# Gated mixing, two attention blocks and a product-key expert layer

A Trainium2 kernel in Tile, and a series of changes to it. Each change is traced through the code, then its result is given.

The kernel carries 256 tokens of width 1024 through `block_a`, `block_b`, `block_c` and `peer`. Weights stream through SBUF tiles and are split into `hi` and `lo` float32r parts, and `mm3` adds three TensorE products per step into PSUM. Eight PSUM banks are shared by tag: four `mm`, three `tr` and one `o`. Work queued with `defer`, `bg` and `ada_units` is issued between weight units by `tick`, so attention and the modulation vectors interleave with the projections. Tile records each tile's reads and writes, assigns slots and places the semaphore waits.

## The inputs

The reference program's inputs, by name, type and shape:

~~~text
x: float32 [1, 256, 1024]
a_norm_g: float32 [1, 1024]
a_w_in: float32 [1, 1024, 6144]
a_ln_g: float32 [1, 2048]
a_ln_b: float32 [1, 2048]
a_ws: float32 [1, 16, 128, 128]
a_bs: float32 [1, 16, 128]
a_w_out: float32 [1, 2048, 1024]
kv_norm_g: float32 [1024]
w_kv: float32 [1024, 256]
b_kv: float32 [256]
b_norm_g: float32 [1, 1024]
b_w_in: float32 [1, 1024, 2048]
b_bq: float32 [1, 1024]
b_sinks: float32 [1, 16]
b_w_out: float32 [1, 1024, 1024]
final_norm_g: float32 [1024]
c_2: float32 [1, 1024]
ada_w_2: float32 [1, 1024, 6144]
ada_b_2: float32 [1, 6144]
norm1_g_2: float32 [1, 1024]
w_in_2: float32 [1, 1024, 3072]
na_rpb_2: float32 [1, 8, 15, 31]
out_norm_na_g_2: float32 [1, 512]
out_norm_dil_g_2: float32 [1, 512]
w_out_2: float32 [1, 1024, 1024]
norm2_g_2: float32 [1, 1024]
peer_wq_2: float32 [1, 1024, 2048]
peer_subkeys_2: float32 [1, 2, 128, 128]
peer_u_2: float32 [1, 16384, 1024]
peer_v_2: float32 [1, 16384, 1024]
final_g_2: float32 [1024]
~~~

## The kernel

This version passes the check below. Parts that the changes do not touch are left out, as marked.

~~~python
import math
from contextlib import ExitStack
import numpy as np
import concourse.bass as bass
import concourse.tile as tile
from concourse import mybir
from concourse._compat import with_exitstack
from concourse.masks import make_identity
import concourse._compat as _compat
def _warn_once_fixed(msg, *args, **kwargs):
    pass
_compat.warn_once_per_call_stack = _warn_once_fixed
_compat.log.warn_once_per_call_stack = _warn_once_fixed
try:
    import concourse.bass as _b
    _b.log.warn_once_per_call_stack = _warn_once_fixed
except Exception:
    pass
F32 = mybir.dt.float32
BF16 = mybir.dt.bfloat16
F32R = mybir.dt.float32r
I32 = mybir.dt.int32
U32 = mybir.dt.uint32
AF = mybir.ActivationFunctionType
OP = mybir.AluOpType
AX = mybir.AxisListType
PSUM = bass.MemoryType.PSUM
DRAM = bass.MemoryType.DRAM
P = 128
S = 256
D = 1024
NT = 2
EPS_A = 1e-5
EPS_B = 1e-6
RT_D = 1.0 / 32.0
BIG = 1e30
V_AN, V_KVN, V_BN, V_OG, V_C, V_BS, NV = 0, 8, 16, 24, 32, 40, 56
class Model:
    def __init__(self, ctx, tc, a, out):
        self.ctx, self.tc, self.nc, self.a, self.out = ctx, tc, tc.nc, a, out
        nc = self.nc
        self.C = ctx.enter_context(tc.tile_pool(name="const", bufs=1))
        self.SM = ctx.enter_context(tc.tile_pool(name="small", bufs=2))
        self.ST = ctx.enter_context(tc.tile_pool(name="stream", bufs=1))
        self.HP = ctx.enter_context(tc.tile_pool(name="hT", bufs=1))
        self.PP = ctx.enter_context(tc.tile_pool(name="psum", bufs=4, space=PSUM))
        self.DR = ctx.enter_context(tc.tile_pool(name="dram", bufs=1, space=DRAM))
# ... lines 48 to 58 left out
    POOL_B = 14
# ... lines 60 to 62 left out
    WARM = (11, 8, 4, 4)
    ENG_D = 15
    ENG_BO, ENG_C, ENG_CO = (15, 15), (15, 15, 15, 15, 15, 15), (15, 15)
    WQ_A, WQ_B = 4, 8
    def plan(self, units):
# ... lines 68 to 72 left out
        new = lambda pool, j: tuple(pool.tile([P, 1024], F32R, name=f"{x}{j}") for x in ("hi", "lo"))
# ... lines 74 to 77 left out
    def more_pairs(self, pool, n):
        for j in range(n):
            pair = tuple(pool.tile([P, 1024], F32R, name=f"{x}x{j}") for x in ("hi", "lo"))
            self.free.append((pair, "once"))
    def load_to(self, n):
        while self.loaded < min(n, len(self.units)):
            src, na = self.units[self.loaded][:2]
            raw = self.ST.tile([P, 1024], F32, name="raw", tag="raw", bufs=self.RB)
            self.nc.sync.dma_start(raw.rearrange("p (a b) -> p a b", a=na), src)
            self.raws[self.loaded] = raw
            self.loaded += 1
    def pair_for(self, i):
        if i == len(self.units) - 1:
            return tuple(self.PV.tile([P, 1024], F32R, name=n, tag=n, bufs=1) for n in ("hi", "lo")), "once"
        for j, (pair, kind) in enumerate(self.free):
            if kind != "deep" or self.units[i][4]:
                return self.free.pop(j)
        return None
# ... lines 96 to 121 left out
    def ahead(self, base):
        for i in sorted(self.held):
            if i < base:
                pair, kind = self.held.pop(i)
                if kind != "once":
                    self.free.append((pair, kind))
        self.split_upto(len(self.units) - (0 if base >= len(self.units) - self.HB - 1 else 1))
    def thaw(self):
        for f in self.later:
            f()
        self.frozen, self.later = False, []
        self.ahead(0)
    def next_unit(self):
        i = self.taken
        self.taken += 1
        self.ahead(i)
        return self.pairs.pop(i)
    def take(self, n):
        i = self.taken
        self.taken += n
        self.ahead(i)
        assert self.split_to >= i + n
        return [self.pairs.pop(i + j) for j in range(n)], lambda j: self.ahead(i + j + 1)
    def defer(self, n, fn):
        self.due.append((self.clock + n, fn))
    def tick(self):
# ... lines 148 to 160 left out
        self.ada_credit += self.ada_rate
        if self.ada_credit >= 1 and not self.ada_wait:
            self.ada_credit -= 1
            if self.ada_units:
                self.ada_units.pop(0)()
    def drain_bg(self):
        while self.bg:
            assert self.bg[0]() is not False
            self.bg.pop(0)
    def drain_due(self):
        due, self.due = sorted(self.due, key=lambda q: q[0]), []
        for _, f in due:
            f()
    def warm(self, n):
        ps = self.o_tile()
        for _ in range(n):
            self.nc.tensor.matmul(ps[:, :384], self.spin[:, :P], self.spin, start=True, stop=True)
    def constants(self):
        nc, C, a = self.nc, self.C, self.a
        self.spin = C.tile([P, 384], BF16, name="spin")
        nc.vector.memset(self.spin, 1.0)
        self.warm(self.WARM[0])
        self.vec = C.tile([P, NV], F32, name="vec")
# ... lines 184 to 190 left out
        self.ident = C.tile([P, P], F32, name="ident")
        make_identity(nc, self.ident)
        self.ones = C.tile([P, P], F32R, name="ones")
        nc.vector.memset(self.ones.bitcast(F32), 1.0)
        self.mhalf = C.tile([P, 4], F32, name="mhalf")
        nc.gpsimd.memset(self.mhalf, -0.5)
        self.iota = C.tile([P, P], F32, name="iota")
        nc.gpsimd.iota(self.iota, pattern=[[1, P]], base=0, channel_multiplier=0,
                       allow_small_or_imprecise_dtypes=True)
    def rows(self, pool, name, n, tag=None):
        t = pool.tile([P, n], F32, name=name, tag=tag or name)
        src = self.a[name]
        self.nc.gpsimd.dma_start(t, bass.AP(tensor=src.tensor, offset=src.offset, ap=[[0, P], [1, n]]))
        return t
    def rstd(self, ss, n, eps):
        nc = self.nc
        m = ss.shape[1]
        v = self.SM.tile([P, m], F32, name="rs_v", tag=f"rs_v{m}")
        nc.gpsimd.tensor_scalar(v, ss, 1.0 / n, eps, op0=OP.mult, op1=OP.add)
        r = self.SM.tile([P, m], F32, name="rs_r", tag=f"rs_r{m}", bufs=4)
        nc.gpsimd.tensor_tensor(r, v, self.mhalf[:, :m], op=OP.pow)
        return r
    def rstd_of(self, s0, s1, eps):
        nc = self.nc
        m = s0.shape[1]
        v = self.SM.tile([P, m], F32, name="rs_v", tag=f"rs_v{m}")
        nc.vector.scalar_tensor_tensor(v, s0, eps, s1, op0=OP.add, op1=OP.add)
        r = self.SM.tile([P, m], F32, name="rs_r", tag=f"rs_r{m}", bufs=4)
        nc.gpsimd.tensor_tensor(r, v, self.mhalf[:, :m], op=OP.pow)
        return r
    def rstd2(self, s2, eps1, eps2):
        nc = self.nc
        m = self.SM.tile([P, 2], F32, name="rs_m", tag="rs_m")
# ... lines 224 to 226 left out
        r = self.SM.tile([P, 2], F32, name="rs_r12", tag="rs_r12", bufs=4)
        nc.gpsimd.tensor_tensor(r, m, self.mhalf[:, :2], op=OP.pow)
        return r[:, 0:1], r[:, 1:2]
    def sumsq(self, src, out_col, scale=1.0):
        nc = self.nc
        junk = self.SM.tile([P, src.shape[1]], BF16, name="junk", tag="junk", bufs=1)
        nc.scalar.activation(junk, src, AF.Square, scale=scale, accum_out=out_col)
    def transposes(self, src, kts, dst, scale=None, src_k0=0, bank=None):
        nc = self.nc
        hi, lo = dst
        def turn(k):
            ps = (bank or self.tr_tile)().rearrange("p (a b) -> p a b", a=2)
            for j in range(2):
                for t in range(NT):
                    kk = k + j - src_k0
                    nc.tensor.transpose(ps[:, j, t * P:(t + 1) * P], src[:, t, kk * P:(kk + 1) * P], self.ident)
            return ps
        if scale is None:
            for k in kts[::2]:
                ps = turn(k)
                nc.scalar.activation(hi[:, k:k + 2], ps, AF.Copy)
                nc.vector.tensor_tensor(lo[:, k:k + 2], ps, hi[:, k:k + 2].bitcast(F32), op=OP.subtract)
            return
        for k0 in kts[::4]:
            both = [(k, turn(k)) for k in (k0, k0 + 2)]
            for j in range(2):
                for k, ps in both:
                    sc = scale[:, k + j:k + j + 1]
                    nc.scalar.activation(hi[:, k + j], ps[:, j], AF.Copy, scale=sc)
                    nc.vector.scalar_tensor_tensor(lo[:, k + j], ps[:, j], sc, hi[:, k + j].bitcast(F32),
                                                   op0=OP.mult, op1=OP.subtract)
    def transposes_tok(self, src, t, dst):
        nc = self.nc
        hi, lo = dst
# ... lines 261 to 269 left out
    def modulate(self, dst, r, shift):
        for n in range(2):
            ns = slice(n * 512, (n + 1) * 512)
            self.nc.vector.scalar_tensor_tensor(dst[:, ns], dst[:, ns], r, shift[:, ns], op0=OP.mult, op1=OP.add)
    def mm3(self, out, l, r, start, stop, shared=False):
        nc = self.nc
        nc.tensor.matmul(out, l[0], r[0], start=start, stop=False, skip_group_check=shared)
        nc.tensor.matmul(out, l[0], r[1], start=False, stop=False, skip_group_check=shared)
        nc.tensor.matmul(out, l[1], r[0], start=False, stop=stop, skip_group_check=shared)
    def mm_tile(self):
        return self.PP.tile([P, 512], F32, name="mm", tag="mm")
    def tr_tile(self):
        return self.PP.tile([P, 512], F32, name="tr", tag="tr", bufs=3)
    def o_tile(self):
        return self.PP.tile([P, 512], F32, name="o", tag="o", bufs=1)
# ... lines 285 to 297 left out
    def gemm_by_tile(self, hT, parts, first, after, hold=False):
# ... lines 299 to 321 left out
        used(q - 1)
    def wunits(self, w, col, k0=0, nk=8, per=2, width=512, scale=None, eng="dve"):
        res = []
        for u in range(nk // per):
            r0 = (k0 + u * per) * P
            res.append((w[r0:r0 + per * P, col:col + width].rearrange("(k p) n -> p k n", p=P), per,
                        None if scale is None else scale + k0 + u * per,
                        eng if isinstance(eng, str) else ("pool", "dve")[eng >> u & 1], True))
        return res
    def u_eng(self, b):
        return "pool" if b < self.POOL_B else "dve"
    def all_units(self, phases="abcd"):
        a, u = self.a, []
# ... lines 335 to 342 left out
        if "b" in phases:
            u += self.wunits(a["b_w_in"], 0, scale=V_BN)
            u += self.wunits(a["w_kv"], 0, per=4, width=256, scale=V_KVN)
            for c in range(1, 4):
                u += self.wunits(a["b_w_in"], c * 512, scale=V_BN)
            for k0 in (0, 4):
                for n in range(2):
# ... lines 350 to 356 left out
        if "d" in phases:
            u += self.wunits(a["wq_n"], 0, eng=self.ENG_D)
            for b in range(4, 16):
                u.append((a["wq"][b - 4].rearrange("p (k c) -> p k c", k=8), 8, None, "dve" if self.WQ_A <= b < self.WQ_B else "pool", False))
            for b in range(P):
                u.append((a["u"][b].rearrange("p (k c) -> p k c", k=8), 8, None, self.u_eng(b), False))
# ... lines 363 to 365 left out
    def ada_plan(self, silu=True):
        nc = self.nc
        self.silu_c = self.C.tile([P, 8], F32, name="silu_c")
        nc.scalar.activation(self.silu_c, self.vec[:, V_C:V_C + 8], AF.Silu)
        self.mods = {}
    def ada_pieces(self, pieces, tile, gtiles, pair=None):
        nc, a, sc = self.nc, self.a, self.silu_c
        raw, acc, bias = {}, {}, {}
        seq = [(pc, k) for pc in pieces for k in range(8)]
        def load(pc, k):
            raw[pc, k] = tile("ada", 2)
            nc.gpsimd.dma_start(raw[pc, k], a["ada_w"][k * P:(k + 1) * P, pc * 1024:(pc + 1) * 1024])
        def step(i):
            pc, k = seq[i]
            row = lambda n: bass.AP(tensor=a[n].tensor, offset=a[n].offset + (pc * D if n == "ada_b" else 0),
                                    ap=[[0, P], [1, D]])
            if k == 0:
                load(pc, 0)
                if pc in (1, 4):
                    nc.gpsimd.dma_start(gtiles[pc], row("norm1_g" if pc == 1 else "norm2_g"))
            if k == 5 and pc not in (2, 4):
                bias[pc] = tile("ada_b", 1) if pc == 5 else gtiles[2 if pc < 2 else 4]
                nc.gpsimd.dma_start(bias[pc], row("ada_b"))
            if k < 7:
                load(pc, k + 1)
            r = raw.pop((pc, k))
            if k == 0:
                acc[pc] = tile("ada_acc", 1)
                nc.vector.tensor_scalar(acc[pc], r, sc[:, 0:1], None, op0=OP.mult)
            else:
                nc.vector.scalar_tensor_tensor(acc[pc], r, sc[:, k:k + 1], acc[pc], op0=OP.mult, op1=OP.add)
            if k == 7:
                self.ada_wait = True
                self.defer(self.ADA_F, lambda: finish(pc))
        def finish(pc):
            hi = lo = None
            if pair:
                hi, lo = pair()
                nc.scalar.activation(hi, acc[pc], AF.Copy)
                nc.gpsimd.tensor_tensor(lo, acc[pc], hi.bitcast(F32), op=OP.subtract)
            if pc not in bias:
                bias[pc] = tile("ada_acc", 1) if pair else tile("ada", 2)
                src = a["ada_b"]
                nc.gpsimd.dma_start(bias[pc], bass.AP(tensor=src.tensor, offset=src.offset + pc * D, ap=[[0, P], [1, D]]))
            self.defer(self.ADA_L if pair or pc == 4 else 0, lambda: product(pc, hi, lo, bias.pop(pc)))
        def product(pc, hi, lo, bias):
            g = gtiles[pc]
            for n in range(2):
                ns = slice(n * 512, (n + 1) * 512)
                ps = self.tr_tile()
                if hi is None:
                    nc.tensor.matmul(ps, self.ones.bitcast(F32), acc[pc][:, ns], start=True, stop=True)
                else:
                    nc.tensor.matmul(ps, self.ones, hi[:, ns], start=True, stop=False)
                    nc.tensor.matmul(ps, self.ones, lo[:, ns], start=False, stop=True)
                if pc in (1, 4):
                    nc.vector.scalar_tensor_tensor(bias[:, ns], ps, 1.0, bias[:, ns], op0=OP.add, op1=OP.add)
                    nc.vector.tensor_tensor(g[:, ns], g[:, ns], bias[:, ns], op=OP.mult)
                else:
                    nc.vector.tensor_tensor(g[:, ns], ps, bias[:, ns], op=OP.add)
            self.mods[pc] = g
            self.ada_wait = False
        return [lambda i=i: step(i) for i in range(len(seq))]
    def block_a(self):
        nc, a = self.nc, self.a
        ctx = ExitStack()
        PA = ctx.enter_context(self.tc.tile_pool(name="pa", bufs=1))
        h, hT = self.h, self.hT
        self.load_to(self.RB)
        wsT = PA.tile([P, 16, P], F32, name="wsT")
        ln_g = PA.tile([P, 2048], F32, name="a_ln_g")
        ln_b = PA.tile([P, 2048], F32, name="a_ln_b")
        def late_loads():
            for t, n in ((ln_g, "a_ln_g"), (ln_b, "a_ln_b")):
                nc.gpsimd.dma_start(t, bass.AP(tensor=a[n].tensor, offset=a[n].offset, ap=[[0, P], [1, 2048]]))
            nc.gpsimd.dma_start(wsT, a["wsT"])
            nc.gpsimd.affine_select(wsT, wsT, pattern=[[0, 16], [1, P]], compare_op=OP.is_ge, fill=0.0,
                                    base=0, channel_multiplier=-1)
        self.defer(4, late_loads)
        self.ada_plan()
        tile = lambda n, b, t=F32: PA.tile([P, 1024], t, name=n, tag=n, bufs=b)
        pair = lambda: (tile("ada", 2, F32R), tile("ada", 2, F32R))
        self.gt = [self.G12.tile([P, D], F32, name=f"mod{i}") for i in range(3)]
        self.ada_units = self.ada_pieces((0, 1, 2), tile, dict(enumerate(self.gt)), pair)
        self.defer(8, lambda: setattr(self, "ada_rate", 0.5))
        self.transposes(h, list(range(self.T0)), hT, scale=self.vec[:, V_AN:V_AN + 8])
        self.warm(self.WARM[1])
        self.split_upto(1)
        self.transposes(h, list(range(self.T0, 8)), hT, scale=self.vec[:, V_AN:V_AN + 8])
        ss = self.SM.tile([P, NT], F32, name="ss", tag="ss")
        rsd = {}
        def stats_x():
            for t in range(NT):
                self.sumsq(h[:, t], ss[:, t:t + 1])
            rsd[0] = self.rstd(ss, D, EPS_A)
        self.defer(2, stats_x)
        v = PA.tile([P, NT, 2048], F32, name="v")
        stats = PA.tile([P, NT, 4, 6], F32, name="stats")
# ... lines 464 to 470 left out
        mv = PA.tile([P, NT, 2], F32, name="mv")
# ... lines 472 to 474 left out
        nmr = PA.tile([P, NT], F32, name="nmr")
        nc.vector.scalar_tensor_tensor(nmr, mv[:, :, 0], -1.0, lr, op0=OP.mult, op1=OP.mult)
        def ln_apply(c):
            cs = slice(c * 512, (c + 1) * 512)
            for t in range(NT):
                nc.scalar.activation(v[:, t, cs], v[:, t, cs], AF.Identity, scale=lr[:, t:t + 1], bias=nmr[:, t:t + 1])
            nc.vector.tensor_tensor(v[:, :, cs], v[:, :, cs], ln_g[:, None, cs].to_broadcast([P, NT, 512]), op=OP.mult)
            nc.vector.tensor_tensor(v[:, :, cs], v[:, :, cs], ln_b[:, None, cs].to_broadcast([P, NT, 512]), op=OP.add)
        ug = PA.tile([P, NT, 2048], F32, name="ug")
        yT = (PA.tile([P, 16, S], F32R, name="yThi"), PA.tile([P, 16, S], F32R, name="yTlo"))
# ... lines 485 to 499 left out
        for c in range(4):
            self.defer(2, lambda c=c: ln_apply(c))
            ps = self.gemm(hT)
            sg = PA.tile([P, NT, 512], F32, name="sg", tag="sg", bufs=2)
# ... lines 504 to 511 left out
        self.ssb = self.SM.tile([P, 2, NT], F32, name="ssb", tag="ssb", bufs=1)
# ... lines 513 to 521 left out
    def attn(self, pool, items, qT, kT, v, bias, sink, osink, ready=lambda: True):
        nc = self.nc
        st = {}
        def score(i):
# ... lines 526 to 528 left out
            pe = pool.tile([P, 512], F32, name="pe", tag="pe", bufs=3)
            key = "sum", tt, heads[0] // 8
            if key not in st:
                st[key] = pool.tile([P, 2, 8], F32, name="den", tag="den", bufs=3)
                st["min", key] = self.SM.tile([P, 8], F32, name="nm", tag="nm", bufs=3), []
# ... lines 534 to 538 left out
            for j, hd in enumerate(heads):
                js = slice(j * nk, (j + 1) * nk)
                s = pool.tile([P, nk], F32, name="sc", tag="sc", bufs=4)
# ... lines 542 to 552 left out
        def tr(i):
# ... lines 554 to 560 left out
            pT = pool.tile([P, 512], F32, name="pT", tag="pT", bufs=2)
# ... lines 562 to 566 left out
        def ov(i):
            tt, heads, kt = items[i]
            pT = st.pop(i)
            grp = heads[0] // 8
            if ("o", tt, grp) not in st:
                st["o", tt, grp] = self.o_tile()
            o = st["o", tt, grp]
            for j, hd in enumerate(heads):
                for q, kk in enumerate(kt):
                    c = j * len(kt) + q
                    nc.tensor.matmul(o[:, (hd % 8) * 64:(hd % 8 + 1) * 64], pT[:, c * P:(c + 1) * P], v(hd, kk),
                                     start=q == 0, stop=q == len(kt) - 1)
            if heads[-1] % 8 == 7:
                osink(tt, grp, st.pop(("o", tt, grp)), st.pop(("sum", tt, grp)))
        n = len(items)
        for i in range(n + 3):
            if i < n:
# ... lines 584 to 586 left out
            if 0 <= i - 3 < n:
                self.bg.append(lambda i=i: ov(i - 3) if ready() else False)
    def block_b(self):
        nc, a = self.nc, self.a
        ctx = ExitStack()
        PB = ctx.enter_context(self.tc.tile_pool(name="pb", bufs=1))
# ... lines 593 to 595 left out
        AT = sub.enter_context(self.tc.tile_pool(name="ab", bufs=1))
        r1 = AT.tile([P, 512], F32, name="r1")
        r2 = AT.tile([P, 512], F32, name="r2")
        b_bq = self.rows(PB, "b_bq", 1024)
        b_kv = self.rows(PB, "b_kv", 256)
        rope = PB.tile([P, NT, 128], F32, name="rope")
        nc.gpsimd.dma_start(rope, a["rope"].rearrange("(t p) d -> p t d", p=P))
        nsink = self.rows(PB, "b_sinks", 16)
        mask = PB.tile([P, S], F32, name="mask")
        nc.gpsimd.memset(mask, 0.0)
        nc.gpsimd.affine_select(mask[:, :P], mask[:, :P], pattern=[[1, P]], compare_op=OP.is_gt, fill=BIG,
                                base=0, channel_multiplier=-1)
        nc.gpsimd.affine_select(mask[:, P:], mask[:, P:], pattern=[[-1, P]], compare_op=OP.is_ge, fill=BIG,
                                base=0, channel_multiplier=1)
        self.bias_tables(AT)
        fng = self.rows(PB, "final_norm_g", 1024)
        self.defer(5, lambda: nc.vector.tensor_scalar(nsink, nsink, -1.0, None, op0=OP.mult))
        q = PB.tile([P, NT, 1024], F32, name="q")
        qT = PB.tile([P, 8, S], F32, name="qT")
        kv = PB.tile([P, NT, 256], F32, name="kv")
        kd = PB.tile([P, NT, 2, 2, 64], F32, name="kd")
        kT = PB.tile([P, 2, 2, S], F32, name="kT")
        nc.gpsimd.memset(kT, 0.0)
        def rotate(src, t, nh, dsts):
            w = nh * 64
            x = src.rearrange("p (h d) -> p h d", d=64)
            u1, u2 = r1[:, :w].rearrange("p (h d) -> p h d", d=64), r2[:, :w].rearrange("p (h d) -> p h d", d=64)
            cos, sin = rope[:, t, :64], rope[:, t, 64:]
            nc.vector.tensor_tensor(u1, x, cos[:, None, :].to_broadcast([P, nh, 64]), op=OP.mult)
            nc.vector.tensor_tensor(u2[:, :, :32], x[:, :, 32:], sin[:, None, :32].to_broadcast([P, nh, 32]), op=OP.mult)
            nc.vector.tensor_tensor(u2[:, :, 32:], x[:, :, :32], sin[:, None, 32:].to_broadcast([P, nh, 32]), op=OP.mult)
            for d in dsts:
                nc.vector.tensor_tensor(d, u1, u2, op=OP.add)
        def q_evac(c, ps):
            cs = slice(c * 512, (c + 1) * 512)
            for t in range(NT):
                nc.vector.scalar_tensor_tensor(q[:, t, cs], ps[t], rs[:, t:t + 1], b_bq[:, cs], op0=OP.mult, op1=OP.add)
        def q_rot(c):
            cs = slice(c * 512, (c + 1) * 512)
            for t in range(NT):
                rotate(q[:, t, cs], t, 8, [q[:, t, cs].rearrange("p (h d) -> p h d", d=64)])
        def q_tr(c):
            for k in range(4 * c, 4 * c + 4, 2):
                ps = self.tr_tile().rearrange("p (a b) -> p a b", a=2)
                for j in range(2):
                    for t in range(NT):
                        nc.tensor.transpose(ps[:, j, t * P:(t + 1) * P], q[:, t, (k + j) * P:(k + j + 1) * P], self.ident)
                nc.scalar.activation(qT[:, k:k + 2], ps, AF.Copy, scale=-0.125)
        q_evac(0, self.gemm(hT))
        ps = self.gemm(hT, per=4, width=256)
        for t in range(NT):
            nc.vector.scalar_tensor_tensor(kv[:, t], ps[t][:, :256], rs[:, t:t + 1], b_kv, op0=OP.mult, op1=OP.add)
            rotate(kv[:, t, :128], t, 2, [kd[:, t, :, 0], kd[:, t, :, 1]])
        def k_tr():
            ps = self.tr_tile().rearrange("p (a b) -> p a b", a=2)
            for n in range(2):
                for t in range(NT):
                    nc.tensor.transpose(ps[:, n, t * P:(t + 1) * P], kd[:, t, n].rearrange("p a d -> p (a d)"), self.ident)
            for half in range(2):
                hs = slice(64 * half, 64 * half + 64)
                nc.vector.tensor_copy(kT[hs, :, half], ps[hs])
        y = q
        yT = (PB.tile([P, 8, S], F32R, name="yThi"), PB.tile([P, 8, S], F32R, name="yTlo"))
        sg = PB.tile([P, NT, 1024], F32, name="sgb")
        done, gated = set(), set()
        def o_evac(tt, grp, o, den):
            nc.vector.tensor_tensor(den[:, 0], den[:, 0], den[:, 1], op=OP.add)
            nc.vector.reciprocal(den[:, 0], den[:, 0])
            gs = slice(grp * 512, (grp + 1) * 512)
            yo = y[:, tt, gs]
            nc.vector.tensor_tensor(yo.rearrange("p (h d) -> p h d", d=64), o.rearrange("p (h d) -> p h d", d=64),
                                    den[:, 0][:, :, None].to_broadcast([P, 8, 64]), op=OP.mult)
            done.add((tt, grp))
            gate(grp)
        def gate(grp):
            if not {(0, grp), (1, grp), ("g", grp)} <= done or grp in gated:
                return
            gated.add(grp)
            gs = slice(grp * 512, (grp + 1) * 512)
            nc.vector.tensor_tensor(y[:, :, gs], y[:, :, gs], sg[:, :, gs], op=OP.mult)
            self.defer(1, lambda: self.transposes(y, list(range(4 * grp, 4 * grp + 4)), yT))
        items = []
        for grp in range(2):
            items += [(0, list(range(8 * grp + i, 8 * grp + 8, 2)), [0]) for i in range(2)]
            items += [(1, [8 * grp + i, 8 * grp + i + 2], [0, 1]) for i in (0, 1, 4, 5)]
        kTv = lambda hd: kT[:, hd // 8, hd % 2]
        qTv = lambda hd: qT[:, hd // 2]
        vv = lambda hd, kk: kv[:, kk, 128 + 64 * (hd // 8):128 + 64 * (hd // 8) + 64]
        bb = lambda hd, tt: mask if tt else mask[:, P:]
        def start():
            self.attn(AT, items, qTv, kTv, vv, bb, nsink, o_evac)
            self.rate = self.RATE_B
        q_rot(0)
        self.defer(1, k_tr)
        self.defer(2, lambda: q_tr(0))
        self.defer(3, start)
        q_evac(1, self.gemm(hT))
        q_rot(1)
        self.defer(2, lambda: q_tr(1))
        for c in range(2):
            ps = self.gemm(hT)
            for t in range(NT):
                nc.scalar.activation(sg[:, t, c * 512:(c + 1) * 512], ps[t], AF.Silu, scale=rs[:, t:t + 1])
            done.add(("g", c))
            gate(c)
        ps = [self.gemm(yT, nk=4, last=False) for n in range(2)]
        self.drain_bg()
        self.drain_due()
        sub.close()
        self.more_pairs(ctx.enter_context(self.tc.tile_pool(name="xb", bufs=1)), 3)
        hf = qT.rearrange("p k t -> p (k t)").rearrange("p (t d) -> p t d", t=NT)
        s2 = [self.SM.tile([P, 2, 2], F32, name="s2", tag="s2") for _ in range(NT)]
        self.xn = xn = sg
        half = lambda n: slice(n * 512, (n + 1) * 512)
        rr = {}
        def add(t, n):
            nc.vector.tensor_tensor(h[:, t, half(n)], h[:, t, half(n)], ps[n][t], op=OP.add)
            self.sumsq(h[:, t, half(n)], s2[t][:, n, 0:1], RT_D)
        def weigh(t, n):
            nc.vector.tensor_tensor(hf[:, t, half(n)], h[:, t, half(n)], fng[:, half(n)], op=OP.mult)
        def pre(t, n):
            self.sumsq(hf[:, t, half(n)], s2[t][:, n, 1:2], RT_D)
            nc.vector.tensor_tensor(xn[:, t, half(n)], hf[:, t, half(n)], self.gt[1][:, half(n)], op=OP.mult)
            if n:
                rr[t] = self.rstd2(s2[t], EPS_A, EPS_B)
                self.later.append(lambda: nc.scalar.activation(h[:, t], hf[:, t], AF.Copy, scale=rr[t][0]))
        def after(t, n):
            if (t, n) == (1, 1):
# ... lines 724 to 732 left out
            if (t, n) == (1, 1):
                self.modulate(xn[:, 1], rr[1][1], self.gt[0])
        self.gemm_by_tile(yT, [(ps[n], 4, 2) for n in range(2)], False, after, True)
        self.PBctx = ctx
    def bias_tables(self, pool):
        nc, a = self.nc, self.a
        nam = pool.tile([P, 64], F32, name="nam")
        nc.gpsimd.dma_start(nam, a["na_mask"])
        flip = pool.tile([P, P], F32, name="flip")
        nc.gpsimd.memset(flip, 0.0)
        for base in (-63, -191):
            nc.gpsimd.affine_select(flip, flip, pattern=[[1, P]], compare_op=OP.not_equal, fill=1.0,
                                    base=base, channel_multiplier=1)
        rpb = a["rpb"]
        rev = {}
        def load(t):
            rev[t] = pool.tile([P, 4, 8, 64], F32, name="rev", tag="rev", bufs=1)
            for r in range(2):
                nc.gpsimd.dma_start(
                    rev[t][r * 64:(r + 1) * 64].rearrange("p j h c -> p (j h) c"),
                    bass.AP(tensor=rpb.tensor, offset=rpb.offset + (7 - 2 * t - r) * 8 * 127,
                            ap=[[1, 64], [127, 32], [1, 64]]))
        def put(t, g):
            ps = self.tr_tile()
            nc.tensor.matmul(ps.rearrange("p (h j c) -> p h j c", h=2, j=4), flip,
                             rev[t][:, :, 2 * g:2 * g + 2, :].rearrange("p j h c -> p h j c"), start=True, stop=True)
            nc.vector.tensor_tensor(self.nab[:, t, 2 * g:2 * g + 2].rearrange("p h (j c) -> p (h j) c", j=4),
                                    nam[:, None, :].to_broadcast([P, 8, 64]),
                                    ps.rearrange("p (a c) -> p a c", c=64), op=OP.subtract)
            if g == 3 and t == 0:
                load(1)
        load(0)
        for t in range(NT):
            for g in range(4):
                self.defer(self.FLIP + 6 * t + g, lambda t=t, g=g: put(t, g))
    def block_c(self):
        nc, a = self.nc, self.a
        x1, hT, xn = self.h, self.hT, self.xn
        psv = [self.mm_tile() for _ in range(NT)]
        def after_v(t, i):
            if t == 0:
                self.transposes_tok(xn[:, 1], 1, hT)
                self.thaw()
        self.gemm_by_tile(hT, [(psv, 0, 4)], True, after_v)
        self.PBctx.close()
        ctx = ExitStack()
        PC = ctx.enter_context(self.tc.tile_pool(name="pc", bufs=1))
        tile_ = lambda n, b: PC.tile([P, 1024], F32, name=n, tag=n, bufs=b)
        self.ada_units = self.ada_pieces((3, 4), tile_, {3: self.gt[0], 4: self.gt[1]})
        self.defer(self.ADA_0, lambda: setattr(self, "ada_rate", self.ADA_C))
        sub = ExitStack()
        AT = sub.enter_context(self.tc.tile_pool(name="ac", bufs=1))
        dib = AT.tile([P, NT, 8, S], F32, name="dib")
        self.defer(self.DIB, lambda: nc.gpsimd.dma_start(dib, a["dil"].rearrange("(t p) h k -> p t h k", p=P)))
        qkT = PC.tile([P, 4, 4, S], F32, name="qkT")
        vs = PC.tile([P, 2, NT, 512], F32, name="vs")
        for t in range(NT):
            nc.vector.tensor_copy(vs[:, 0, t], psv[t])
        def proj_T(slot, scale):
            ps = [self.mm_tile() for _ in range(2)]
            for u in range(4):
                hi, lo = self.next_unit()
                for j in range(2):
                    k = 2 * u + j
                    for c in range(4):
                        cs = slice(j * 512 + c * P, j * 512 + (c + 1) * P)
                        o = ps[c // 2][:, (c % 2) * S:(c % 2 + 1) * S]
                        self.mm3(o, (hi[:, cs], lo[:, cs]), (hT[0][:, k], hT[1][:, k]), k == 0 and c % 2 == 0,
                                 k == 7 and c % 2 == 1, shared=True)
                self.tick()
            for i in range(2):
                dst = qkT[:, slot, 2 * i:2 * i + 2]
                nc.scalar.activation(dst, ps[i].rearrange("p (a b) -> p a b", a=2), AF.Copy, scale=scale)
        yo = PC.tile([P, NT, 1024], F32, name="yo")
        yT = (PC.tile([P, 8, S], F32R, name="yThi"), PC.tile([P, 8, S], F32R, name="yTlo"))
        og = self.vec[:, V_OG:V_OG + 8]
        def o_evac(slot):
            def f(tt, grp, o, den):
                nc.vector.reciprocal(den[:, 0], den[:, 0])
                dst = yo[:, tt, slot * 512:(slot + 1) * 512]
                nc.vector.tensor_tensor(dst.rearrange("p (h d) -> p h d", d=64), o.rearrange("p (h d) -> p h d", d=64),
                                        den[:, 0][:, :, None].to_broadcast([P, 8, 64]), op=OP.mult)
                ss = self.SM.tile([P, 1], F32, name="ss1", tag="ss1", bufs=4)
# ... lines 816 to 818 left out
                if tt == 1:
                    self.defer(self.O_LAG, lambda: turn(slot))
            return f
        vs_ready = []
        turned = []
        def turn(slot):
            self.transposes(yo, list(range(4 * slot, 4 * slot + 4)), yT, scale=og,
                            bank=None if slot else self.mm_tile)
            turned.append(slot)
        def run_attn(slot, bias, rate):
            items = [(t, [i, i + 2], [0, 1]) for t in range(NT) for i in (0, 1, 4, 5)]
            half = lambda hd: slice(64 * (hd % 2), 64 * (hd % 2) + 64)
            self.attn(AT, items, lambda hd: qkT[half(hd), 2 * slot, hd // 2], lambda hd: qkT[half(hd), 2 * slot + 1, hd // 2],
                      lambda hd, kk: vs[:, slot, kk, hd * 64:(hd + 1) * 64], lambda hd, tt: bias[:, tt, hd], None,
                      o_evac(slot), lambda: slot == 0 or vs_ready)
            self.rate = rate
        proj_T(0, -0.125)
# ... lines 836 to 838 left out
        proj_T(3, 1.0)
        run_attn(1, dib, self.RATE_C1)
        ps = self.gemm(hT)
        for t in range(NT):
            nc.vector.tensor_copy(vs[:, 1, t], ps[t])
        vs_ready.append(1)
        self.rate = self.RATE_C2
        while not turned:
            self.tick()
        ps = [self.gemm(yT, nk=4, last=False) for n in range(2)]
        self.drain_bg()
        self.drain_due()
        assert not self.ada_units
        sub.close()
        self.more_pairs(ctx.enter_context(self.tc.tile_pool(name="xc", bufs=1)), 3)
        s1 = [self.SM.tile([P, 2], F32, name="s1", tag="s1") for _ in range(NT)]
        self.x2d = self.DR.tile([S, D], F32, name="x2d")
        tmp, rr = {}, {}
        xm = qkT.rearrange("p s k t -> p (s k t)")[:, :2 * D].rearrange("p (t d) -> p t d", t=NT)
        half = lambda n: slice(n * 512, (n + 1) * 512)
        def gate(t, n):
            tmp[t, n] = PC.tile([P, 512], F32, name="x2t", tag="x2t", bufs=2)
            nc.vector.tensor_tensor(tmp[t, n], ps[n][t], self.gt[2][:, half(n)], op=OP.mult)
        def add(t, n):
            nc.vector.tensor_tensor(x1[:, t, half(n)], x1[:, t, half(n)], tmp[t, n], op=OP.add)
        def pre(t, n):
            self.sumsq(x1[:, t, half(n)], s1[t][:, n:n + 1], RT_D)
            nc.vector.tensor_tensor(xm[:, t, half(n)], x1[:, t, half(n)], self.gt[1][:, half(n)], op=OP.mult)
            if n:
                rr[t] = self.rstd_of(s1[t][:, 0:1], s1[t][:, 1:2], EPS_B)
# ... lines 869 to 885 left out
        def after_q(t, i):
            if t == 0:
                self.transposes_tok(xm[:, 1], 1, hT)
                self.thaw()
        self.gemm_by_tile(hT, [(self.wq_first, 0, 4)], True, after_q)
        ctx.close()
    def wq_mm(self, o, u, c):
        for k in range(8):
            ks = slice(k * P, (k + 1) * P)
            self.mm3(o[:, c], (u[0][:, ks], u[1][:, ks]), (self.hT[0][:, k, c], self.hT[1][:, k, c]), k == 0, k == 7)
    def peer(self):
        nc, a, hT = self.nc, self.a, self.hT
        ctx = ExitStack()
        PE_ = ctx.enter_context(self.tc.tile_pool(name="pg", bufs=1))
        G = PE_.tile([P, P, S], F32, name="G")
        ctx2 = ExitStack()
        PR = ctx2.enter_context(self.tc.tile_pool(name="pr", bufs=1))
# ... lines 903 to 921 left out
        slotT = PR.tile([P, 3, S], F32, name="slotT")
# ... lines 923 to 926 left out
        def scores(hd, qs):
            ps = self.tr_tile()
            for t in range(NT):
                for p_ in range(2):
                    c = (t * 2 + p_) * P
                    nc.tensor.matmul(ps[:, c:c + P], qs[:, p_, t * P:(t + 1) * P], skT[:, p_], start=True, stop=True)
            nc.scalar.activation(scb[:, hd], ps.rearrange("p (t q n) -> p t q n", t=NT, q=2), AF.Copy)
        def top16(vals, tvo, tio, n):
            wks.append(wks.pop(0))
            wk = wks[0][:, :n]
            nc.vector.max(tvo[:, 0:8], vals)
            nc.vector.max_index(tio[:, 0:8], tvo[:, 0:8], vals)
            nc.vector.match_replace(wk, tvo[:, 0:8], vals, -3e38)
            nc.vector.max(tvo[:, 8:16], wk)
            nc.vector.max_index(tio[:, 8:16], tvo[:, 8:16], wk)
        def route_part(hd, t, p_):
            top16(scb[:, hd, t, p_], tv[:, t, hd, p_], ti[:, t, hd, p_], P)
        RT = {}
        def cands(t):
# ... lines 946 to 955 left out
            RT[t] = PR.tile([P, 8, 16], U32, name="bj", tag="bj")
        def best(t, hd):
            top16(cv[:, hd], bv[:, hd], RT[t][:, hd], 50)
        def best_ids(t, hd):
            nc.vector.tensor_copy(bjf[:, hd], RT[t][:, hd])
            nc.vector.tensor_tensor(eq, i50[:, None, :].to_broadcast([P, 16, 50]),
                                    bjf[:, hd][:, :, None].to_broadcast([P, 16, 50]), op=OP.is_equal)
            nc.vector.tensor_tensor(eq, eq, ci[:, hd][:, None, :].to_broadcast([P, 16, 50]), op=OP.mult)
            nc.vector.tensor_reduce(ids[:, hd], eq, axis=AX.X, op=OP.add)
        def gates(t):
# ... lines 966 to 968 left out
            sm = PR.tile([P, 8], F32, name="gs", tag="gs")
# ... lines 970 to 977 left out
        def gates_T(t):
            ps = self.tr_tile()
            ts = slice(t * P, (t + 1) * P)
            for j, src in enumerate((idf[:, 0], idf[:, 1], g_.rearrange("p h k -> p (h k)"))):
                nc.tensor.transpose(ps[:, j * P:(j + 1) * P], src, self.ident)
            nc.vector.tensor_copy(slotT[:, :, ts], ps[:, :3 * P].rearrange("p (j n) -> p j n", j=3))
# ... lines 984 to 986 left out
        def g_onehots(t0):
            o = PR.tile([P, 4, P], F32, name="oh", tag="oh", bufs=2)
            og = PR.tile([P, 4, P], F32, name="ohg", tag="ohg", bufs=2)
# ... lines 990 to 995 left out
        def g_product(t0):
            gps[t0] = ps = self.tr_tile()
            o, og = ohs.pop(t0)
            for j in range(4):
                nc.tensor.matmul(ps[:, j * P:(j + 1) * P], o[:, j], og[:, j], start=True, stop=True)
# ... lines 1001 to 1009 left out
        def u_store(b):
            o = ups.pop(b)
            nt = state["tok"]
            if nt:
                ge = PR.tile([P, S], F32, name="ge", tag="ge", bufs=2)
# ... lines 1015 to 1046 left out
        W = {}
        def wsplit(b):
# ... lines 1049 to 1051 left out
            hi = pool.tile([P, S], F32R, name="whi", tag="whi", bufs=bufs)
            lo = pool.tile([P, S], F32R, name="wlo", tag="wlo", bufs=bufs)
# ... lines 1054 to 1059 left out
        def q_turn(hd):
            ps = self.tr_tile().rearrange("p (a b) -> p a b", a=2)
            for j in range(2):
                for t in range(NT):
                    cs = slice((2 * hd + j) * P, (2 * hd + j + 1) * P)
                    nc.tensor.transpose(ps[:, j, t * P:(t + 1) * P], qn[:, t, cs], self.ident)
            nc.scalar.activation(qts[hd % 3], ps, AF.Copy)
        def q_done(hd, n):
            self.defer(n, lambda: scores(hd, qts[hd % 3]))
            for t in range(NT):
                for p_ in range(2):
                    self.bg.append(lambda t=t, p_=p_: route_part(hd, t, p_))
# ... lines 1072 to 1104 left out
        PV = self.PV = ctx.enter_context(self.tc.tile_pool(name="pv", bufs=1))
        ys = [[self.mm_tile() for _ in range(2)] for _ in range(NT)]
        def v_mm(t, n, w, v, b):
            ts, ns = slice(t * P, (t + 1) * P), slice(n * 512, (n + 1) * 512)
            self.mm3(ys[t][n], (w[0][:, ts], w[1][:, ts]), (v[0][:, ns], v[1][:, ns]), b == 0, b == P - 1)
# ... lines 1110 to 1114 left out
        def tile_(n, bufs):
            spare[n].append(spare[n].pop(0))
            return spare[n][0]
        last = 3
        wsplit(1)
        for b in range(P - last):
# ... lines 1121 to 1126 left out
            if b == 40:
# ... lines 1128 to 1130 left out
                self.ada_units = self.ada_pieces([5], tile_, {5: g2}, lambda: [
                    PV.tile([P, 1024], F32R, name=n, tag=n, bufs=1) for n in ("hi", "lo")])
# ... lines 1133 to 1138 left out
        for t in range(NT):
            s3 = self.SM.tile([P, 2], F32, name="s1", tag="s1")
# ... lines 1141 to 1158 left out
    def run(self):
        tc = self.tc
        with tc.tile_pool(name="resid", bufs=1) as self.R, tc.tile_pool(name="g12", bufs=1) as self.G12, \
                tc.tile_pool(name="stream2", bufs=1) as self.ST2:
            self.plan(self.all_units())
            self.h = self.R.tile([P, NT, D], F32, name="h")
            self.constants()
            self.hT = (self.HP.tile([P, 8, S], F32R, name="hThi"), self.HP.tile([P, 8, S], F32R, name="hTlo"))
            self.block_a()
            with tc.tile_pool(name="tables", bufs=1) as T:
                self.nab = T.tile([P, NT, 8, S], F32, name="nab")
# ... lines 1170 to 1173 left out
def model_kernel(ctx, tc, args, out):
    Model(ctx, tc, args, out).run()
# ... lines 1176 to 1213 left out
def kernel(**inputs):
# ... lines 1215 to 1218 left out
    args = {k: nc.dram_tensor(f"in_{k}", v.shape, mybir.dt.from_np(v.dtype), kind="ExternalInput").ap()
            for k, v in arrays.items()}
    out = nc.dram_tensor("out_0", (1, S, D), F32, kind="ExternalOutput").ap()
# ... lines 1222 to 1226 left out
~~~

## The check

Each version is built for the chip and then run in the instruction-level simulator with its race detector on. The run must end, and the outputs must be finite and agree with the reference within bounds. A version can fail by a data race (a PSUM bank conflict among them), a semaphore race, a deadlock, NaN or inf, wrong values, a read of memory that it has not written, or a refusal by the build. The simulator fills memory that was never written with NaN and refuses most reads of bytes that still belong to an earlier tile. Tile gives a tile its slot at its first write; tiles of one tag take their slots in the order in which the code first writes them, while other ready work may be reordered; a deadlock over slots is found when the kernel is built.

## Change 1, to the kernel above

~~~diff
--- before.py
+++ after.py
@@ -779,11 +779,11 @@
         PC = ctx.enter_context(self.tc.tile_pool(name="pc", bufs=1))
         tile_ = lambda n, b: PC.tile([P, 1024], F32, name=n, tag=n, bufs=b)
         self.ada_units = self.ada_pieces((3, 4), tile_, {3: self.gt[0], 4: self.gt[1]})
-        self.defer(self.ADA_0, lambda: setattr(self, "ada_rate", self.ADA_C))
+        self.ada_rate = self.ADA_C
         sub = ExitStack()
         AT = sub.enter_context(self.tc.tile_pool(name="ac", bufs=1))
         dib = AT.tile([P, NT, 8, S], F32, name="dib")
-        self.defer(self.DIB, lambda: nc.gpsimd.dma_start(dib, a["dil"].rearrange("(t p) h k -> p t h k", p=P)))
+        self.defer(6, lambda: nc.gpsimd.dma_start(dib, a["dil"].rearrange("(t p) h k -> p t h k", p=P)))
         qkT = PC.tile([P, 4, 4, S], F32, name="qkT")
         vs = PC.tile([P, 2, NT, 512], F32, name="vs")
         for t in range(NT):
@@ -822,8 +822,7 @@
         vs_ready = []
         turned = []
         def turn(slot):
-            self.transposes(yo, list(range(4 * slot, 4 * slot + 4)), yT, scale=og,
-                            bank=None if slot else self.mm_tile)
+            self.transposes(yo, list(range(4 * slot, 4 * slot + 4)), yT, scale=og)
             turned.append(slot)
         def run_attn(slot, bias, rate):
             items = [(t, [i, i + 2], [0, 1]) for t in range(NT) for i in (0, 1, 4, 5)]
~~~

The change sets `ada_rate` to `ADA_C` at once in `block_c`, defers the `dib` load by 6 ticks instead of `DIB`, and gives `turn(0)` its banks from `tr_tile`. Two things are to be checked: whether the three `tr` slots suffice for the two banks `transposes` holds together beside the other `tr` users, and whether `gt[0]` and `gt[1]` are rewritten only after `block_b`'s last reads.

`tr_tile` has `bufs=3`. For `turn(0)` the slice `kts[::4]` yields one pass: `both` takes two banks, eight transposes fill them, and four `nc.scalar.activation` and four `nc.vector.scalar_tensor_tensor` calls read them before `transposes` returns. None of those readers needs another `tr` slot. `product` takes one bank per `n` and reads it before the next. Attention hands `pT` on in SBUF and accumulates its value products in `o_tile`. Two of three slots are held, as `turn(1)` already holds them in the kernel above, and in the printed lines of `block_c` a later request waits for readers written earlier, so no circle forms.

In `block_b`, `pre` reads `self.gt[1]` and `modulate` reads `self.gt[0]`; the function put in `self.later` reads only `hf` and `rr[t][0]`. `block_c` sets `ada_rate` after all of these are issued. The first rewrite is the `ada_b` load into `gtiles[4]`, that is `gt[1]`, at `k == 5` of piece 3; `product` of piece 3 writes `gt[0]` afterwards. `ada_wait` keeps piece 4's `norm2_g` load behind that product. The recorded write-after-read dependencies make each rewrite wait for the earlier reads.

Verdict: it passes the check.

Result: the version passed the check.

## Change 2, to the kernel above

~~~diff
--- before.py
+++ after.py
@@ -826,7 +826,7 @@
                             bank=None if slot else self.mm_tile)
             turned.append(slot)
         def run_attn(slot, bias, rate):
-            items = [(t, [i, i + 2], [0, 1]) for t in range(NT) for i in (0, 1, 4, 5)]
+            items = [(t, [i, i + 1], [0, 1]) for t in range(NT) for i in (0, 2, 4, 6)]
             half = lambda hd: slice(64 * (hd % 2), 64 * (hd % 2) + 64)
             self.attn(AT, items, lambda hd: qkT[half(hd), 2 * slot, hd // 2], lambda hd: qkT[half(hd), 2 * slot + 1, hd // 2],
                       lambda hd, kk: vs[:, slot, kk, hd * 64:(hd + 1) * 64], lambda hd, tt: bias[:, tt, hd], None,
~~~

The change makes `run_attn` in `block_c` pair adjacent heads, `[i, i + 1]`, where it paired heads of equal parity. Two things are to be checked: whether matmuls of one item that read different partition halves of `qkT` never write one PSUM bank at the same time, and whether `ov` reaches `heads[-1] % 8 == 7` only after every head of the group has been accumulated in `o`.

`half(hd)` gives partitions 0 to 63 for an even head and 64 to 127 for an odd one, and both score operands are cut with it. The first item is now `[0, 1]` with two key blocks, so each head has 256 columns. `js = slice(j * nk, (j + 1) * nk)` puts head 0 at columns 0 to 255 and head 1 at 256 to 511, together the 512 fp32 values of one bank, on all 128 partitions.

The two matmuls follow each other on TensorE with operands starting at partitions 0 and 64, which are two row tiles. The Trainium skill, page "PSUM — Partial Sum Buffer", states that different row tiles may not access one bank at the same time and that software must synchronize them; disjoint columns do not help. No printed line puts a wait between the two heads.

Per `t` the items end in heads 1, 3, 5 and 7, so `heads[-1] % 8 == 7` comes after all eight heads are in `o`. That place holds; the score bank is written by two unordered row tiles, which a chip does not tolerate either.

Verdict: it fails with a data race.

Result: the version failed with a data race.

~~~text
PsumBankConflict: PSUM bank conflict (core 0): PE WRITE(tr_3046) and the earlier PE WRITE(tr_3046) both use PSUM bank 1, partitions 0-31, and nothing orders them: the earlier instruction is PE instruction #1695 and engine PE is only synchronized with PE instructions through #1664. PSUM collision: two Tensor Engine matmuls from different row tiles (stationary operands at SBUF partitions 0 and 64, tiling mode 64x128) write the same PSUM bank quadrant (partitions 0-127 and 0-127) without ordering. The PE array runs different row tiles of one tiling mode concurrently; on trn2 this is NRT error 1004 (PSUM_COLLISION) at 4 or more fp32 columns per matmul and silently wrong sums at 1-2 columns. Order the two with a semaphore wait, or put them on different banks. (neuron-cc's scheduler fences such pairs, in a pass concourse does not run; Tile serializes the accesses to each PSUM bank.)
[cut]
~~~

## Change 3, on top of change 1

~~~diff
--- before.py
+++ after.py
@@ -614,8 +614,7 @@
         qT = PB.tile([P, 8, S], F32, name="qT")
         kv = PB.tile([P, NT, 256], F32, name="kv")
         kd = PB.tile([P, NT, 2, 2, 64], F32, name="kd")
-        kT = PB.tile([P, 2, 2, S], F32, name="kT")
-        nc.gpsimd.memset(kT, 0.0)
+        kT = PB.tile([P, 2, S], F32, name="kT")
         def rotate(src, t, nh, dsts):
             w = nh * 64
             x = src.rearrange("p (h d) -> p h d", d=64)
@@ -651,9 +650,7 @@
             for n in range(2):
                 for t in range(NT):
                     nc.tensor.transpose(ps[:, n, t * P:(t + 1) * P], kd[:, t, n].rearrange("p a d -> p (a d)"), self.ident)
-            for half in range(2):
-                hs = slice(64 * half, 64 * half + 64)
-                nc.vector.tensor_copy(kT[hs, :, half], ps[hs])
+            nc.vector.tensor_copy(kT, ps)
         y = q
         yT = (PB.tile([P, 8, S], F32R, name="yThi"), PB.tile([P, 8, S], F32R, name="yTlo"))
         sg = PB.tile([P, NT, 1024], F32, name="sgb")
@@ -678,8 +675,8 @@
         for grp in range(2):
             items += [(0, list(range(8 * grp + i, 8 * grp + 8, 2)), [0]) for i in range(2)]
             items += [(1, [8 * grp + i, 8 * grp + i + 2], [0, 1]) for i in (0, 1, 4, 5)]
-        kTv = lambda hd: kT[:, hd // 8, hd % 2]
-        qTv = lambda hd: qT[:, hd // 2]
+        kTv = lambda hd: kT[64 * (hd % 2):64 * (hd % 2) + 64, hd // 8]
+        qTv = lambda hd: qT[64 * (hd % 2):64 * (hd % 2) + 64, hd // 2]
         vv = lambda hd, kk: kv[:, kk, 128 + 64 * (hd // 8):128 + 64 * (hd // 8) + 64]
         bb = lambda hd, tt: mask if tt else mask[:, P:]
         def start():
~~~

The change drops the zero-padded per-parity copies in `kT`, fills it with one copy, and lets `kTv` and `qTv` select 64 partitions per head. Two things are to be checked: whether all score matmuls that share a PSUM bank read the same partition half, and whether both halves of `kT` hold the full key of each kv head, with every element read written by `k_tr`.

The items take heads from `range(8 * grp + i, 8 * grp + 8, 2)` or from `[8 * grp + i, 8 * grp + i + 2]`. In group 0 these are 0, 2, 4, 6 and 1, 3, 5, 7, then the pairs 0/2, 1/3, 4/6 and 5/7. `kTv` and `qTv` both cut at `64 * (hd % 2)`, so every score matmul of an item uses one row tile. Four heads of 128 columns, or two of 256, fill 512 columns, one bank. An item of the other parity therefore writes another tile, and a reused slot waits for the earlier tile's readers.

`rotate` writes the keys to `kd[:, t, :, 0]` and again to `kd[:, t, :, 1]`. Transposing `kd[:, t, n]` as `p (a d)` puts the 64 key dimensions of kv head `n` on partitions 0 to 63 and again on 64 to 127. Four transposes fill 2 × 256 columns, and `nc.vector.tensor_copy(kT, ps)` writes all of `kT`. `hd // 8` selects the kv head that `vv` also uses, and the omitted products were with zeros.

Verdict: it passes the check.

Result: the version passed the check.

## Change 4, on top of change 3

~~~diff
--- before.py
+++ after.py
@@ -673,8 +673,8 @@
             self.defer(1, lambda: self.transposes(y, list(range(4 * grp, 4 * grp + 4)), yT))
         items = []
         for grp in range(2):
-            items += [(0, list(range(8 * grp + i, 8 * grp + 8, 2)), [0]) for i in range(2)]
-            items += [(1, [8 * grp + i, 8 * grp + i + 2], [0, 1]) for i in (0, 1, 4, 5)]
+            items += [(0, list(range(8 * grp + 4 * i, 8 * grp + 4 * i + 4)), [0]) for i in range(2)]
+            items += [(1, [8 * grp + i, 8 * grp + i + 1], [0, 1]) for i in (0, 2, 4, 6)]
         kTv = lambda hd: kT[64 * (hd % 2):64 * (hd % 2) + 64, hd // 8]
         qTv = lambda hd: qT[64 * (hd % 2):64 * (hd % 2) + 64, hd // 2]
         vv = lambda hd, kk: kv[:, kk, 128 + 64 * (hd // 8):128 + 64 * (hd // 8) + 64]
@@ -776,11 +776,11 @@
         PC = ctx.enter_context(self.tc.tile_pool(name="pc", bufs=1))
         tile_ = lambda n, b: PC.tile([P, 1024], F32, name=n, tag=n, bufs=b)
         self.ada_units = self.ada_pieces((3, 4), tile_, {3: self.gt[0], 4: self.gt[1]})
-        self.ada_rate = self.ADA_C
+        self.defer(self.ADA_0, lambda: setattr(self, "ada_rate", self.ADA_C))
         sub = ExitStack()
         AT = sub.enter_context(self.tc.tile_pool(name="ac", bufs=1))
         dib = AT.tile([P, NT, 8, S], F32, name="dib")
-        self.defer(6, lambda: nc.gpsimd.dma_start(dib, a["dil"].rearrange("(t p) h k -> p t h k", p=P)))
+        self.defer(self.DIB, lambda: nc.gpsimd.dma_start(dib, a["dil"].rearrange("(t p) h k -> p t h k", p=P)))
         qkT = PC.tile([P, 4, 4, S], F32, name="qkT")
         vs = PC.tile([P, 2, NT, 512], F32, name="vs")
         for t in range(NT):
@@ -819,10 +819,11 @@
         vs_ready = []
         turned = []
         def turn(slot):
-            self.transposes(yo, list(range(4 * slot, 4 * slot + 4)), yT, scale=og)
+            self.transposes(yo, list(range(4 * slot, 4 * slot + 4)), yT, scale=og,
+                            bank=None if slot else self.mm_tile)
             turned.append(slot)
         def run_attn(slot, bias, rate):
-            items = [(t, [i, i + 2], [0, 1]) for t in range(NT) for i in (0, 1, 4, 5)]
+            items = [(t, [i, i + 1], [0, 1]) for t in range(NT) for i in (0, 2, 4, 6)]
             half = lambda hd: slice(64 * (hd % 2), 64 * (hd % 2) + 64)
             self.attn(AT, items, lambda hd: qkT[half(hd), 2 * slot, hd // 2], lambda hd: qkT[half(hd), 2 * slot + 1, hd // 2],
                       lambda hd, kk: vs[:, slot, kk, hd * 64:(hd + 1) * 64], lambda hd, tt: bias[:, tt, hd], None,
~~~

The change groups adjacent heads in the attention items of `block_b` and `block_c`, and restores the deferred `ada_rate`, the `DIB` delay and `mm_tile` for `turn(0)`. Two things are to be checked: whether matmuls on different partition halves of `qT`, `kT` and `qkT` never write one PSUM bank at the same time, and whether each group's last item comes after all its other heads.

The first item of `block_b` is now `(0, [0, 1, 2, 3], [0])`. `kTv` and `qTv` cut at `64 * (hd % 2)`, so heads 0 and 2 read partitions 0 to 63, and heads 1 and 3 read 64 to 127. With one key block each head has 128 columns. `js` places head 0 at columns 0 to 127 and head 1 at 128 to 255 of the item's 512-column bank, on all 128 partitions.

Head 1's matmul follows head 0's on TensorE from another row tile. The Trainium skill, page "TensorE: Matmul & The Clock Gate", states that matmuls in distinct row groups run concurrently, about 4 ns apart; program order therefore does not separate them, and no printed line adds a wait. Two row tiles write one bank, which harms a chip too. `[i, i + 1]` in `run_attn` repeats the fault on `qkT`, but `block_c` consumes the `xn` that `block_b` produces, so `block_b` meets it first.

Each group's items for one `tt` end in heads 3 and 7, or 1, 3, 5 and 7, so `osink` still comes last.

Verdict: it fails with a data race.

Result: the version failed with a data race.

~~~text
PsumBankConflict: PSUM bank conflict (core 0): PE WRITE(tr_1904) and the earlier PE WRITE(tr_1904) both use PSUM bank 2, partitions 0-31, and nothing orders them: the earlier instruction is PE instruction #1045 and engine PE is only synchronized with PE instructions through #1031. PSUM collision: two Tensor Engine matmuls from different row tiles (stationary operands at SBUF partitions 0 and 64, tiling mode 64x128) write the same PSUM bank quadrant (partitions 0-127 and 0-127) without ordering. The PE array runs different row tiles of one tiling mode concurrently; on trn2 this is NRT error 1004 (PSUM_COLLISION) at 4 or more fp32 columns per matmul and silently wrong sums at 1-2 columns. Order the two with a semaphore wait, or put them on different banks. (neuron-cc's scheduler fences such pairs, in a pass concourse does not run; Tile serializes the accesses to each PSUM bank.)
[cut]
~~~

## Change 5, on top of change 3

~~~diff
--- before.py
+++ after.py
@@ -377,15 +377,8 @@
             nc.gpsimd.dma_start(raw[pc, k], a["ada_w"][k * P:(k + 1) * P, pc * 1024:(pc + 1) * 1024])
         def step(i):
             pc, k = seq[i]
-            row = lambda n: bass.AP(tensor=a[n].tensor, offset=a[n].offset + (pc * D if n == "ada_b" else 0),
-                                    ap=[[0, P], [1, D]])
             if k == 0:
                 load(pc, 0)
-                if pc in (1, 4):
-                    nc.gpsimd.dma_start(gtiles[pc], row("norm1_g" if pc == 1 else "norm2_g"))
-            if k == 5 and pc not in (2, 4):
-                bias[pc] = tile("ada_b", 1) if pc == 5 else gtiles[2 if pc < 2 else 4]
-                nc.gpsimd.dma_start(bias[pc], row("ada_b"))
             if k < 7:
                 load(pc, k + 1)
             r = raw.pop((pc, k))
@@ -403,13 +396,16 @@
                 hi, lo = pair()
                 nc.scalar.activation(hi, acc[pc], AF.Copy)
                 nc.gpsimd.tensor_tensor(lo, acc[pc], hi.bitcast(F32), op=OP.subtract)
-            if pc not in bias:
-                bias[pc] = tile("ada_acc", 1) if pair else tile("ada", 2)
-                src = a["ada_b"]
-                nc.gpsimd.dma_start(bias[pc], bass.AP(tensor=src.tensor, offset=src.offset + pc * D, ap=[[0, P], [1, D]]))
-            self.defer(self.ADA_L if pair or pc == 4 else 0, lambda: product(pc, hi, lo, bias.pop(pc)))
+            src = a["ada_b"]
+            bias = tile("ada_acc", 1) if pair else tile("ada", 2)
+            nc.gpsimd.dma_start(bias, bass.AP(tensor=src.tensor, offset=src.offset + pc * D, ap=[[0, P], [1, D]]))
+            self.defer(self.ADA_L if pair else 0, lambda: product(pc, hi, lo, bias))
         def product(pc, hi, lo, bias):
             g = gtiles[pc]
+            if pc in (1, 4):
+                gain = tile("ada", 2)
+                src = a["norm1_g" if pc == 1 else "norm2_g"]
+                nc.gpsimd.dma_start(gain, bass.AP(tensor=src.tensor, offset=src.offset, ap=[[0, P], [1, D]]))
             for n in range(2):
                 ns = slice(n * 512, (n + 1) * 512)
                 ps = self.tr_tile()
@@ -776,11 +772,11 @@
         PC = ctx.enter_context(self.tc.tile_pool(name="pc", bufs=1))
         tile_ = lambda n, b: PC.tile([P, 1024], F32, name=n, tag=n, bufs=b)
         self.ada_units = self.ada_pieces((3, 4), tile_, {3: self.gt[0], 4: self.gt[1]})
-        self.ada_rate = self.ADA_C
+        self.defer(self.ADA_0, lambda: setattr(self, "ada_rate", self.ADA_C))
         sub = ExitStack()
         AT = sub.enter_context(self.tc.tile_pool(name="ac", bufs=1))
         dib = AT.tile([P, NT, 8, S], F32, name="dib")
-        self.defer(6, lambda: nc.gpsimd.dma_start(dib, a["dil"].rearrange("(t p) h k -> p t h k", p=P)))
+        self.defer(self.DIB, lambda: nc.gpsimd.dma_start(dib, a["dil"].rearrange("(t p) h k -> p t h k", p=P)))
         qkT = PC.tile([P, 4, 4, S], F32, name="qkT")
         vs = PC.tile([P, 2, NT, 512], F32, name="vs")
         for t in range(NT):
@@ -819,7 +815,8 @@
         vs_ready = []
         turned = []
         def turn(slot):
-            self.transposes(yo, list(range(4 * slot, 4 * slot + 4)), yT, scale=og)
+            self.transposes(yo, list(range(4 * slot, 4 * slot + 4)), yT, scale=og,
+                            bank=None if slot else self.mm_tile)
             turned.append(slot)
         def run_attn(slot, bias, rate):
             items = [(t, [i, i + 2], [0, 1]) for t in range(NT) for i in (0, 1, 4, 5)]
~~~

The change loads the `ada_b` row in `finish` and the norm gain in `product`, both into ring tiles, and restores the deferred `ada_rate`, `DIB` and `mm_tile`. Two things are to be checked: whether the two-slot `ada` ring can give `gain` a slot while `hi` and `lo` await their matmuls, and whether the operand that `product` multiplies by `bias` holds the norm gain.

In `block_a`, `pair` takes `hi` and `lo` from the `ada` tag, which has two slots. `product` then asks for `gain = tile("ada", 2)` and fills it by DMA, written before the matmuls that read `hi` and `lo`. Those matmuls need `self.ones`, `hi`, `lo` and a `tr` bank; the VectorE readers that free the bank use `ps`, `bias` and `g`. None needs `gain`, so they are ready work, they run, and the slot comes free. No circle forms there.

For pieces 1 and 4 `product` ends with `nc.vector.tensor_tensor(g[:, ns], g[:, ns], bias[:, ns], op=OP.mult)`, where `g = gtiles[pc]`. The version it starts from filled `gtiles[1]` by DMA at `k == 0`; that load is deleted, and so are the bias loads into `gtiles`. The gain now goes to `gain`, which no line reads. Of the `gt` tiles, piece 0 writes only `gt[0]`. At piece 1, `n = 0`, the multiply therefore reads 512 columns of `gt[1]` that nothing has written. Piece 4 would multiply the old `gt[1]` in `block_c`, but piece 1, queued in `block_a`, comes first.

Verdict: it reads memory that it has not written, or goes out of bounds.

Result: the version read memory that it had not written, or went out of bounds.

~~~text
RuntimeError: Attempt to read data for sbuf tensor mod1_144 (id: 34) accessed memory that's uninitialized
~~~
